# A change to a kernel

A Trainium2 kernel in Tile. Each change is traced through the code before it is run; then its result is given, and at the end why.

## The inputs

From the reference program:

~~~python
D_MODEL = 1024
BATCH = 1
SEQ = 1024
DEPTH = 1
POOL_WINDOWS = (2, 4, 8, 16)
POOL_WIDTH = D_MODEL // 2
POOL_GROUP = POOL_WIDTH // len(POOL_WINDOWS)
N_HEADS = 8
QK_NOPE = 64
QK_ROPE = 32
QK_HEAD = QK_NOPE + QK_ROPE
V_HEAD = 64
ATTN_WIDTH = N_HEADS * V_HEAD
Q_LORA = D_MODEL // 4
KV_LORA = D_MODEL // 8
MIX_WIDTH = POOL_WIDTH + ATTN_WIDTH
IN_SPLITS = (POOL_WIDTH, POOL_WIDTH, Q_LORA, KV_LORA, QK_ROPE, ATTN_WIDTH)
IN_WIDTH = sum(IN_SPLITS)
ROPE_THETA = 10000.0
Q_BLOCK = 128
EPS = 1e-6
kernel_name = "hybrid_pool_mla_adaln_encoder_layer"
_drawn_inputs = setup_inputs
def setup_inputs(seed: int = 0) -> dict:
    key = jax.random.key(seed)
    ks = jax.random.split(key, 20)
    L, D = DEPTH, D_MODEL
    nrm = lambda k, shape, fan: jax.random.normal(k, shape, jnp.float32) * fan ** -0.5
    gain = lambda k, shape: 1.0 + 0.05 * jax.random.normal(k, shape, jnp.float32)
    return {
        "x": jax.random.normal(ks[0], (BATCH, SEQ, D), jnp.float32),
        "c": jax.random.normal(ks[1], (BATCH, D), jnp.float32),
        "positions": jnp.tile(jnp.arange(SEQ, dtype=jnp.int32)[None, :], (BATCH, 1)),
        "ada_w": nrm(ks[2], (L, D, 3 * D), D) * 0.5,
        "ada_b": 0.02 * jax.random.normal(ks[3], (L, 3 * D), jnp.float32),
        "norm_g": gain(ks[4], (L, D)),
        "w_in": nrm(ks[5], (L, D, IN_WIDTH), D),
        "pool_w": nrm(ks[6], (L, len(POOL_WINDOWS), POOL_GROUP, POOL_GROUP), POOL_GROUP),
        "pool_scale": gain(ks[7], (L, POOL_WIDTH)),
        "g_q_lat": gain(ks[8], (L, Q_LORA)),
        "w_uq": nrm(ks[9], (L, Q_LORA, N_HEADS * QK_HEAD), Q_LORA),
        "g_kv_lat": gain(ks[10], (L, KV_LORA)),
        "w_ukv": nrm(ks[11], (L, KV_LORA, N_HEADS * (QK_NOPE + V_HEAD)), KV_LORA),
        "g_qnorm": gain(ks[12], (L, QK_HEAD)),
        "g_knorm": gain(ks[13], (L, QK_HEAD)),
        "w_out": nrm(ks[14], (L, MIX_WIDTH, D), MIX_WIDTH),
    }
def setup_inputs(seed=0):
    import zlib
    import numpy as np
    out = dict(_drawn_inputs(seed))
    spreads = {}
    factors = {'ada_b': 5.407,
     'norm_g': 5.913,
     'pool_scale': 8.0,
     'g_q_lat': 8.0,
     'w_uq': 4.902,
     'g_kv_lat': 8.0,
     'g_qnorm': 8.0,
     'g_knorm': 8.0}
    for name, (base, spread) in spreads.items():
        noise = np.random.default_rng([zlib.crc32(name.encode()), seed]).standard_normal(out[name].shape)
        drawn = base * np.exp(spread * noise) if base else spread * noise
        out[name] = __import__('jax').numpy.asarray(drawn.astype(out[name].dtype))
    for name, factor in factors.items():
        out[name] = (out[name] * factor).astype(out[name].dtype)
    return out
~~~

## The kernel

This version passes the check below. Parts that the changes do not touch are left out, as marked.

~~~python
from contextlib import ExitStack
import concourse.bass as bass
import concourse.tile as tile
from concourse import mybir
from concourse._compat import with_exitstack
from concourse.masks import make_identity
F32 = mybir.dt.float32
F32R = mybir.dt.float32r
F16 = mybir.dt.float16
I32 = mybir.dt.int32
AF = mybir.ActivationFunctionType
ALU = mybir.AluOpType
AX = mybir.AxisListType
PSUM = bass.MemoryType.PSUM
P = 128
S = 1024
D = 1024
NK = 8
H = 8
LAT = 416
HD = 96
HW = 97
VW = 130
EPS = 1e-6
WINDOWS = (2, 4, 8, 16)
MAGIC = 12582912.0
TWO_PI_PARTS = (6.28125, 0.001934051513671875, 1.255422830581665e-06, 2.430839973754928e-10)
INV_2PI = 0.15915494309189535
GC = 384
XH = 6
XS = (0, 1)
YX = (1, 2)
SMK = 0
SQ = 512
TBK = 4
YS = (8, 9, 10, 11, 12, 13)
NF = 6
LAG = 6
RR = (1,)
RS = 4
ONE = ()
GTG = ("xl5", "xh6", "xl6", "xh7")
RT = ("xh4", "xl4", "xh5", "xh1")
LN2 = 0.6931471805599453
SM_AB, SM_NG, SM_GL, SM_PS, SM_INV, SM_EDGE, SM_N = 0, 24, 32, 35, 39, 55, 119
@with_exitstack
def body(ctx, tc, small, cond, xT, ada_sc, ada_sh, ada_gt, w_lat, w_fm, pool_w, w_uq, w_ukv, gains, pos, w_out, out):
    nc = tc.nc
    V, A, G, T, SY = nc.vector, nc.scalar, nc.gpsimd, nc.tensor, nc.sync
    def f32(ap):
        return ap.bitcast(F32)
    cp = ctx.enter_context(tc.tile_pool(name="const", bufs=1))
    wp = ctx.enter_context(tc.tile_pool(name="wring", bufs=2))
    xp = ctx.enter_context(tc.tile_pool(name="xsplit", bufs=1))
    def const(shape, name, dt=F32):
        return cp.tile(shape, dt, tag=name, name=name)
# ... lines 57 to 69 left out
    ebias = const([P, 1], "ebias")
    V.memset(ebias, 6.0 * LN2)
    ab1 = const([P, NK], "ab1")
    a_col = const([P, NK], "a_col")
# ... lines 74 to 80 left out
    esc = const([P, 1], "esc")
    nesc = const([P, 1], "nesc")
    xh = [xp.tile([P, S], F32R, tag=f"xh{k}", name=f"xh{k}") for k in range(NK)]
    xl = [xp.tile([P, S], F32R, tag=f"xl{k}", name=f"xl{k}") for k in range(NK)]
    def mod_col(dst, w, cb):
        V.scalar_tensor_tensor(w, w, 1.0, cb, ALU.mult, ALU.mult, accum_out=dst)
    def rsqrt0(y, v):
        V.tensor_scalar(y.bitcast(I32), v.bitcast(I32), 1, None, ALU.logical_shift_right)
        V.tensor_scalar(y.bitcast(I32), y.bitcast(I32), -1.0, 1597463007.0, ALU.mult, ALU.add)
    def rsqrt_(tmp, dst, ssq, n, d):
        v, t = tmp[:, 0, :n], tmp[:, 1, :n]
        V.tensor_scalar(v, ssq, 1.0 / d, EPS, ALU.mult, ALU.add)
        rsqrt0(dst, v)
        for _ in range(3):
            V.tensor_tensor(t, dst, dst, ALU.mult)
            V.scalar_tensor_tensor(t, t, -0.5, v, ALU.mult, ALU.mult)
            V.scalar_tensor_tensor(dst, t, 1.5, dst, ALU.add, ALU.mult)
    pre = ctx.enter_context(ExitStack())
    bank = pre.enter_context(tc.tile_pool(name="psB", bufs=7, space=PSUM))
    smallp = pre.enter_context(tc.tile_pool(name="psC", bufs=1, space=PSUM))
    def bk(name):
        return bank.tile([P, 512], F32, tag="b", name=name)
    def sbk(name):
        return smallp.tile([P, 512], F32, tag="sm", name=name)
    fm_ps = {}
    def fm_weights(i):
        raw = wp.tile([P, NK, P], F32, tag="raw", name=f"fraw{i}")
        SY.dma_start(raw, w_fm[i])
        hi = wp.tile([P, NK, P], F32R, tag="whi", name=f"whi{i}")
        lo = wp.tile([P, NK, P], F32R, tag="wlo", name=f"wlo{i}")
        for k in range(NK):
            ak = a_col[:, k:k + 1]
            A.activation(hi[:, k, :], raw[:, k, :], AF.Copy, scale=ak)
            V.scalar_tensor_tensor(lo[:, k, :], raw[:, k, :], ak, f32(hi[:, k, :]), ALU.mult, ALU.subtract)
        return raw, hi, lo
    def fm_bias(i, pb):
        G.tensor_tensor(pb, pb, shift.unsqueeze(2).broadcast_to([P, NK, P]), ALU.mult)
        for n in (4, 2, 1):
            G.tensor_tensor(pb[:, :n], pb[:, :n], pb[:, n:2 * n], ALU.add)
        psb = sbk(f"psb{i}")
        T.matmul(psb[:, 0:1], pb[:, 0, :], ones[:, 0:1], start=True, stop=True)
        V.tensor_copy(bias_fm[:, i:i + 1], psb[:, 0:1])
    def fm_mm(i, hi, lo, k0=0, k1=NK):
        if k0 == 0:
            fm_ps[i] = [bk(f"fps{i}_{n}") for n in range(2)]
        ps = fm_ps[i]
        for k in range(k0, k1):
            for j, (w, x_) in enumerate(((hi, xh), (hi, xl), (lo, xh))):
                for n in range(2):
                    T.matmul(ps[n], w[:, k, :], x_[k][:, n * 512:(n + 1) * 512],
                             start=(k == 0 and j == 0), stop=(k == NK - 1 and j == 2))
        return ps
    fm_w = {}
    def fm_tile(i):
        if i not in fm_w:
            fm_w[i] = fm_weights(i)
        raw, hi, lo = fm_w.pop(i)
        if i + 1 < 12:
            fm_w[i + 1] = fm_weights(i + 1)
        ps = fm_mm(i, hi, lo)
        fm_bias(i, raw)
        return ps
    tab = ctx.enter_context(ExitStack())
    tb = tab.enter_context(tc.tile_pool(name="tab", bufs=1, side="right"))
    TA = tb.tile([P, NK, 32], F32, tag="TA", name="TA")
    TB = tb.tile([P, NK, 32], F32, tag="TB", name="TB")
    krr = tb.tile([P, NK, 32], F32, tag="krr", name="krr")
    rqk = tb.tile([P, 2, NK, H], F32, tag="rqk", name="rqk")
    up = ctx.enter_context(ExitStack())
    mp = up.enter_context(tc.tile_pool(name="mid", bufs=1, side="right"))
    lat = mp.tile([P, NK, LAT], F32, tag="lat", name="lat")
    rlat = mp.tile([P, 2, NK], F32, tag="rlat", name="rlat")
    gn = rb[:, 704:896].rearrange("p (i c) -> p i c", i=2)
    ggk = mp.tile([P, 64], F32, tag="ggk", name="ggk")
    gqr, gkr = gn[:, 0, 64:], gn[:, 1, 64:]
    KA = krr
    KB = mp.tile([P, NK, 32], F32, tag="KB", name="KB")
    pos_i = mp.tile([P, NK], I32, tag="pos_i", name="pos_i")
    posf = mp.tile([P, NK], F32, tag="posf", name="posf")
    wu_tags = ("wuqh", "wuql", "wkvh", "wkvl")
    with ExitStack() as pa:
        ap = pa.enter_context(tc.tile_pool(name="pA", bufs=1))
        cb = ap.tile([P, D], F32, tag="cb", name="cb")
        SY.dma_start(sm, small)
        SY.dma_start(cb, cond)
        A.activation(cb, cb, AF.Silu)
        wlh = [ap.tile([P, LAT], F32R, tag=f"wlh{k}", name=f"wlh{k}") for k in range(NK)]
        wll = [ap.tile([P, LAT], F32R, tag=f"wll{k}", name=f"wll{k}") for k in range(NK)]
        wlr = [ap.tile([P, LAT], F32, tag=f"wlr{k}", name=f"wlr{k}") for k in range(NK)]
        sumsq = ap.tile([P, S], F32, tag="sumsq", name="sumsq")
        a_raw = ap.tile([P, NK], F32, tag="a_raw", name="a_raw")
        sh_raw = ap.tile([P, NK], F32, tag="sh_raw", name="sh_raw")
        NT1 = 7
        lps = [bk(f"lps{t}") for t in range(NT1)]
        def lat_mm(ps, t, k, passes=(0, 1, 2)):
            ts_ = slice(t * P, (t + 1) * P)
            for i in passes:
                l, r = ((xh, wlh), (xh, wll), (xl, wlh))[i]
                T.matmul(ps[:, :LAT], l[k][:, ts_], r[k], start=(k == 0 and i == 0),
                         stop=(k == NK - 1 and i == 2))
        ascs = []
        for k in range(NK):
            pool, tag = (wp, "raw") if k in (0, 1, 6, 7) else (mp, wu_tags[k - 2])
            ascs.append(pool.tile([P, D], F32, tag=tag, name=f"asc{k}"))
        def lat_prep(k):
            xr = ap.tile([P, S], F32, tag="xr", name=f"xr{k}", bufs=3)
            asc = ascs[k]
            SY.dma_start(asc, ada_sc[k])
            if k == 0:
                V.tensor_scalar(ab1, adab_s[:, 8:16], 1.0, None, ALU.add)
            SY.dma_start(xr, xT[k])
            SY.dma_start(wlr[k], w_lat[k])
            mod_col(a_raw[:, k:k + 1], asc, cb)
            V.tensor_scalar(a_col[:, k:k + 1], a_raw[:, k:k + 1], ab1[:, k:k + 1], ng_s[:, k:k + 1],
                            ALU.add, ALU.mult)
            A.activation(xh[k], xr, AF.Copy)
            G.tensor_tensor(xl[k], xr, f32(xh[k]), ALU.subtract)
            A.activation(wlh[k], wlr[k], AF.Copy, scale=a_col[:, k:k + 1])
            V.scalar_tensor_tensor(wll[k], wlr[k], a_col[:, k:k + 1], f32(wlh[k]), ALU.mult, ALU.subtract)
            return xr
        def lat_sq(k, xr):
            if k == 0:
                A.activation(sumsq, xr, AF.Square)
            else:
                sq = ap.tile([P, S], F32, tag="sq", name=f"sq{k}", bufs=2)
                A.activation(sq, xr, AF.Square)
                for eng, c_ in ((V, slice(0, SQ)), (G, slice(SQ, S))):
                    eng.tensor_tensor(sumsq[:, c_], sumsq[:, c_], sq[:, c_], ALU.add)
        def small_loads():
            SY.dma_start(gn, gains)
            SY.dma_start(pos_i, pos)
        def tables():
            V.tensor_tensor(ggk, gn[:, 0, 0:64], gn[:, 1, 0:64], ALU.mult)
            gm = rb[:, 512:704].rearrange("p (i c) -> p i c", i=3)
            p2 = ap.tile([P, 4], F32, tag="p2", name="p2")
            for i, g_ in enumerate((ggk, gqr, gkr)):
                n = g_.shape[1]
                V.scalar_tensor_tensor(gm[:, i, :n], g_, -1.0, g_, ALU.mult, ALU.max)
                V.tensor_reduce(p2[:, i:i + 1], gm[:, i, :n], AX.X, ALU.max)
            V.tensor_scalar(p2[:, 0:3], p2[:, 0:3], 1e-15, 1e15, ALU.max, ALU.min)
            V.tensor_scalar(p2[:, 0:3].bitcast(I32), p2[:, 0:3].bitcast(I32), 0x7F800000, None, ALU.bitwise_and)
# ... lines 222 to 268 left out
        rsqrt_(ap.tile([P, 2, NK], F32, tag="rx", name="rx"), rstd, pst[:, :NK], NK, D)
# ... lines 270 to 273 left out
        for d in range(NK):
            if d < 4:
                ash = mp.tile([P, D], F32, tag=wu_tags[d], name=f"ash{d}")
            elif d < 7:
                ash = ap.tile([P, D], F32, tag="xr", name=f"ash{d}", bufs=3)
            else:
                ash = ap.tile([P, D], F32, tag="sq", name=f"ash{d}", bufs=2)
# ... lines 281 to 285 left out
        for t in range(NK):
            dg = ap.tile([P, P], F32, tag="dg", name=f"dg{t}", bufs=3)
# ... lines 288 to 295 left out
        lacc = ap.tile([P, LAT], F32, tag="lacc", name="lacc")
# ... lines 297 to 306 left out
        for t in range(NK):
            V.scalar_tensor_tensor(lat[:, t, :], lat[:, t, :], rstd[:, t:t + 1], lbias, ALU.mult, ALU.add)
            for j, (c0, c1) in enumerate(((0, 256), (256, 384))):
                jk = ap.tile([P, 256], F32, tag="ljk", name=f"ljk{t}{j}", bufs=2)
                A.activation(jk[:, :c1 - c0], lat[:, t, c0:c1], AF.Square, accum_out=lssq[:, j, t:t + 1])
        wuqh = mp.tile([P, 2, 768], F32R, tag="wuqh", name="wuqh")
        wuql = mp.tile([P, 2, 768], F32R, tag="wuql", name="wuql")
        wkvh = mp.tile([P, 1024], F32R, tag="wkvh", name="wkvh")
        wkvl = mp.tile([P, 1024], F32R, tag="wkvl", name="wkvl")
        for k in range(2):
            uqr = ap.tile([P, 768], F32, tag="xr", name=f"uqr{k}", bufs=3)
# ... lines 318 to 321 left out
        ukr = ap.tile([P, 1024], F32, tag="xr", name="ukr", bufs=3)
# ... lines 323 to 325 left out
        rsqrt_(cp.tile([P, 2, NK], F32, tag="rq", name="rq"), rlat[:, 0, :], lssq[:, 0, :], NK, 256)
        rsqrt_(cp.tile([P, 2, NK], F32, tag="rk", name="rk"), rlat[:, 1, :], lssq[:, 1, :], NK, 128)
        sqv = ap.tile([P, 512], F32, tag="sq", name="sqv", bufs=2)
# ... lines 329 to 339 left out
    qp = ctx.enter_context(tc.tile_pool(name="qkv", bufs=1, reuse_waits="tile"))
    QT = qp.tile([P, NK, H, HD], F32, tag="QT", name="QT")
    KT = qp.tile([P, NK, H, HD], F32, tag="KT", name="KT")
    VT = qp.tile([P, NK, H, VW], F16, tag="VT", name="VT")
    G.memset(VT[:, :, :, 64:65], 1.0)
    yp = [qp.tile([P, S], F32, tag="yp0", name="yp0")]
    upl = up.enter_context(tc.tile_pool(name="pU", bufs=1, side="right"))
    ssq = upl.tile([P, 2, NK, H], F32, tag="ssq", name="ssq")
    kr2 = upl.tile([P, NK], F32, tag="kr2", name="kr2")
    rkv = upl.tile([P, NK], F32, tag="rkv", name="rkv")
    V.tensor_scalar(rkv, rlat[:, 1, :], vsc, None, ALU.mult)
    def rope_key():
        V.tensor_tensor(KA, lat[:, :, 384:416], KA, ALU.mult)
        V.tensor_tensor(KB, lat[:, :, 384:416], KB, ALU.mult)
        V.tensor_tensor(krr[:, :, 0:16], KA[:, :, 0:16], KB[:, :, 16:32], ALU.subtract)
        V.tensor_tensor(krr[:, :, 16:32], KA[:, :, 16:32], KB[:, :, 0:16], ALU.add)
    def rb_mul(dst, ps):
        for n in range(2):
            V.tensor_tensor(dst[:, n * 512:(n + 1) * 512], ps[n], rb[:, n * 512:(n + 1) * 512], ALU.mult)
    def up_tr(t):
        pt = sbk(f"pt{t}")
        for j in range(3):
            T.transpose(pt[:, j * P:(j + 1) * P], lat[:, t, j * P:(j + 1) * P], ident)
        lth = upl.tile([P, 3, P], F32R, tag="lth", name=f"lth{t}", bufs=2)
        ltl = upl.tile([P, 3, P], F32R, tag="ltl", name=f"ltl{t}", bufs=2)
        p3 = pt[:, :384].rearrange("p (j c) -> p j c", j=3)
        A.activation(lth, p3, AF.Copy)
        V.tensor_tensor(ltl, p3, f32(lth), ALU.subtract)
        return lth, ltl
    def up_tok(t, lth, ltl):
        rq = rlat[:, 0, t:t + 1]
        rk = rlat[:, 1, t:t + 1]
        for n in range(2):
# ... lines 373 to 380 left out
            A.activation(pqv, pqv, AF.Square, scale=rq)
            V.tensor_reduce(ssq[:, 0, t, n * 4:n * 4 + 4], pqv, AX.X, ALU.add)
        pkv = []
        for n in range(2):
            pk = bk(f"pk{t}{n}")
            for i, (l, r) in enumerate(((lth, wkvh), (lth, wkvl), (ltl, wkvh))):
                T.matmul(pk, l[:, 2, :], r[:, n * 512:(n + 1) * 512], start=(i == 0), stop=(i == 2))
            pkv.append(pk.rearrange("p (h d) -> p h d", h=H))
        V.scalar_tensor_tensor(KT[:, t, :, 0:64], pkv[0], rk, ggk.unsqueeze(1).broadcast_to([P, H, 64]),
                               ALU.mult, ALU.mult)
        A.activation(pkv[0], pkv[0], AF.Square, scale=rk)
        V.tensor_reduce(ssq[:, 1, t, :], pkv[0], AX.X, ALU.add)
        A.activation(VT[:, t, :, 0:64], pkv[1], AF.Copy, scale=rkv[:, t:t + 1])
        V.scalar_tensor_tensor(VT[:, t, :, 65:129], pkv[1], rkv[:, t:t + 1], VT[:, t, :, 0:64],
                               ALU.mult, ALU.subtract)
        jk = upl.tile([P, 32], F32, tag="jk", name=f"jk{t}", bufs=2)
        A.activation(jk, lat[:, t, 384:416], AF.Square, accum_out=kr2[:, t:t + 1])
    def up_norm():
        V.tensor_tensor(ssq[:, 1], ssq[:, 1], kr2.unsqueeze(2).broadcast_to([P, NK, H]), ALU.add)
        tmp = upl.tile([P, 2, P], F32, tag="lth", name="rh", bufs=2)
        rsqrt_(tmp, rqk.rearrange("p a t h -> p (a t h)"), ssq.rearrange("p a t h -> p (a t h)"), 2 * NK * H, 96)
        V.tensor_scalar(rqk[:, 0], rqk[:, 0], 128.0 * HD ** -0.5, None, ALU.mult)
        V.tensor_scalar(rqk[:, 1], rqk[:, 1], ksc, None, ALU.mult)
# ... lines 404 to 409 left out
    for t in range(NK):
        if t == 2:
            fm_w[2] = fm_weights(2)
        nxt = up_tr(t + 1) if t + 1 < NK else None
        up_tok(t, *lt)
        lt = nxt
# ... lines 416 to 419 left out
    gp = ctx.enter_context(tc.tile_pool(name="gates", bufs=1, reuse_waits="tile"))
    yp += [gp.tile([P, S], F32, tag=f"yp{i}", name=f"yp{i}") for i in range(1, 4)]
    dpx = ctx.enter_context(ExitStack())
    dp = dpx.enter_context(tc.tile_pool(name="pD", bufs=1, side="right", reuse_waits="tile"))
    def pool_sums(gi, ps):
        w = WINDOWS[gi]
        u = dp.tile([P, S + 16], F32, tag="t0", name=f"u{gi}")
        G.memset(u[:, 0:8], 0.0)
        G.memset(u[:, S + 8:], 0.0)
        uc = u[:, 8:S + 8]
        rb_mul(uc, ps)
        A.activation(uc, uc, AF.Identity, bias=bias_fm[:, 2 * gi + 1:2 * gi + 2])
        s_ = gp.tile([P, S + 16], F32, tag="gT0", name=f"s{gi}_0")
        G.tensor_tensor(s_[:, 1:S + 15], u[:, 0:S + 14], u[:, 1:S + 15], ALU.add)
        lo_, m = 1, 1
        for lev in range(gi):
            n_ = gp.tile([P, S + 16], F32, tag=f"gT{1 - lev % 2}", name=f"s{gi}_{lev + 1}")
            l2, h2 = lo_ + m, S + 16 - lo_ - m
            G.tensor_tensor(n_[:, l2:h2], s_[:, l2 - m:h2 - m], s_[:, l2 + m:h2 + m], ALU.add)
            s_, lo_, m = n_, l2, m * 2
        hw = w // 2
        V.tensor_tensor(s_[:, 8:8 + hw], s_[:, 8:8 + hw], edge_s[:, gi * 16:gi * 16 + hw], ALU.mult)
        V.tensor_tensor(s_[:, S + 8 - hw:S + 8], s_[:, S + 8 - hw:S + 8],
                        edge_s[:, gi * 16 + 8:gi * 16 + 8 + hw], ALU.mult)
        sc = s_[:, 8:S + 8]
        V.scalar_tensor_tensor(sc, sc, 1.0 / w, uc, ALU.mult, ALU.subtract)
        dh = gp.tile([P, S], F32R, tag="gT2", name=f"dh{gi}")
        dl = gp.tile([P, S], F32R, tag="gT3", name=f"dl{gi}")
        A.activation(dh, sc, AF.Copy)
        V.tensor_tensor(dl, sc, f32(dh), ALU.subtract)
        return dh, dl
    def pool_map(gi, dh, dl):
        pwr = dp.tile([P, P], F32, tag="pwr", name=f"pwr{gi}")
        SY.dma_start(pwr, pool_w[gi])
        pwh = dp.tile([P, P], F32R, tag="pwh", name=f"pwh{gi}")
        pwl = dp.tile([P, P], F32R, tag="pwl", name=f"pwl{gi}")
# ... lines 456 to 464 left out
    def up_tail(t):
        V.tensor_tensor(QT[:, t], QT[:, t], rqk[:, 0, t, :].unsqueeze(2).broadcast_to([P, H, HD]), ALU.mult)
        V.tensor_tensor(KT[:, t, :, 0:64], KT[:, t, :, 0:64],
                        rqk[:, 1, t, :].unsqueeze(2).broadcast_to([P, H, 64]), ALU.mult)
        V.tensor_tensor(KT[:, t, :, 64:], krr[:, t, :].unsqueeze(1).broadcast_to([P, H, 32]),
                        rqk[:, 1, t, :].unsqueeze(2).broadcast_to([P, H, 32]), ALU.mult)
        ra = dp.tile([P, H, 32], F32, tag="ra", name=f"ra{t}")
        rbt = dp.tile([P, H, 32], F32, tag="rbt", name=f"rbt{t}")
        V.tensor_tensor(ra, QT[:, t, :, 64:], TA[:, t, :].unsqueeze(1).broadcast_to([P, H, 32]), ALU.mult)
        V.tensor_tensor(rbt, QT[:, t, :, 64:], TB[:, t, :].unsqueeze(1).broadcast_to([P, H, 32]), ALU.mult)
        V.tensor_tensor(QT[:, t, :, 64:80], ra[:, :, 0:16], rbt[:, :, 16:32], ALU.subtract)
        V.tensor_tensor(QT[:, t, :, 80:96], ra[:, :, 16:32], rbt[:, :, 0:16], ALU.add)
    pend = None
    for gi in range(4):
        if gi == 0:
            up_tail(0)
        else:
            rb_mul(yp[gi], fm_tile(2 * gi))
            A.activation(yp[gi], yp[gi], AF.Silu, bias=bias_fm[:, 2 * gi:2 * gi + 1])
        ps = fm_tile(2 * gi + 1) if gi else fm_ps[1]
        if pend is not None:
            pool_map(*pend)
        pend = (gi, *pool_sums(gi, ps))
        if gi:
            up_tail(2 * gi - 1)
# ... lines 490 to 492 left out
    def gate_tile(i, ps):
        gT[i] = gp.tile([P, S], F32, tag=f"gT{i}", name=f"gT{i}")
        rb_mul(gT[i], ps)
        A.activation(gT[i], gT[i], AF.Silu, bias=bias_fm[:, 8 + i:9 + i])
    gate_tile(0, fm_tile(8))
    ps = fm_tile(9)
    pool_map(*pend)
    gate_tile(1, ps)
    dpx.close()
    tab.close()
    dpx = ctx.enter_context(ExitStack())
    dp = dpx.enter_context(tc.tile_pool(name="pD2", bufs=1, side="right", reuse_waits="tile"))
    ep = ctx.enter_context(tc.tile_pool(name="pE", bufs=2, reuse_waits="tile"))
    qs, ks, mx = {}, {}, {}
    rs = [bk, bk]
    srcs = {}
    def src_init(b, tiles):
        srcs[b] = tiles
        for w in range(2):
            V.memset(tiles[w][:, :, :, 0:1], 0.0)
            V.memset(tiles[w][:, :, :, HW:], 0.0)
        V.memset(tiles[1][:, 0, :, 0:1], 1.0)
    def conv_hi(h, w, t0=0, t1=NK):
        V.tensor_copy(srcs[h % 2][w][:, 0, t0:t1, 1:HW], (QT, KT)[w][:, t0:t1, h, :])
    def conv_lo(h, w, eng, t0=0, t1=NK):
        s_ = srcs[h % 2][w]
        eng.tensor_tensor(s_[:, 1, t0:t1, 1:HW], (QT, KT)[w][:, t0:t1, h, :], s_[:, 0, t0:t1, 1:HW], ALU.subtract)
    def turn(h, w):
        if h == 0:
            d_ = (dp.tile([P, 2, S], F16, tag="t2", name="q0") if w == 0 else
                  dp.tile([P, 2, S], F16, tag="t3", name="k0"))
        else:
            d_ = xp.tile([P, 2, S], F16, tag=f"x{'hl'[w]}{h % 3}", name=f"{'qk'[w]}{h}")
        SY.dma_start_transpose(d_.rearrange("p a (t c) -> p (a t) c", c=P),
                               srcs[h % 2][w].rearrange("p a t c -> p (a t c)"))
        (qs, ks)[w][h] = (d_[:, 0], d_[:, 1])
    def prep_max(h, qt, n, r=None):
        if qt == 0 and n == 0:
            mx[h] = ep.tile([P, 4, 2], F32, tag="mx", name=f"mx{h}")
        ps = rs[n if r is None else r](f"rs{h}{qt}{n}")
        T.matmul(ps, qs[h][0][:HW, qt * P:(qt + 1) * P], ks[h][0][:HW, n * 512:(n + 1) * 512],
                 start=True, stop=True)
        V.tensor_reduce(mx[h][:, qt, n:n + 1], ps, AX.X, ALU.max)
    nms = {}
    def prep_nm(h):
        nms[h] = ep.tile([P, 4], F32R, tag="nm", name=f"nm{h}")
        V.tensor_reduce(nms[h], mx[h], AX.X, ALU.max, negate=True)
    def prep_row(h):
        nm = nms[h]
        ps = rs[0](f"row{h}")
        for i in range(4):
            T.matmul(ps[0:1, i * P:(i + 1) * P], nm[:, i:i + 1], identr, start=True, stop=True)
        A.activation(qs[h][0][0:1, 0:512], ps[0:1, :], AF.Copy)
    src_init(0, [dp.tile([P, 2, NK, P], F16, tag=f"t{w}", name=f"src0{w}") for w in range(2)])
    for w in (1, 0):
# ... lines 548 to 552 left out
    for j in range(8):
        ps = fm_mm(11, hi, lo, j, j + 1)
        if 2 <= j < 6:
            prep_max(0, j - 2, 0)
            prep_max(0, j - 2, 1)
        if j == 4:
            src_init(1, [xp.tile([P, 2, NK, P], F16, tag=f"x{a}3", name=f"src1{a}") for a in "hl"])
# ... lines 560 to 563 left out
        if j == 5:
            prep_nm(0)
        if j == 6:
            prep_row(0)
    fm_bias(11, raw)
    gT[3] = gp.tile([P, S], F32, tag="gT3", name="gT3")
    rb_mul(gT[3], ps)
    pre.close()
    ctx.enter_context(tc.manual_schedule())
    stp = ctx.enter_context(tc.tile_pool(name="psS", bufs=2, space=PSUM, reuse_waits="tile"))
    avp = ctx.enter_context(tc.tile_pool(name="psV", bufs=1, space=PSUM, reuse_waits="tile"))
    rsp = ctx.enter_context(tc.tile_pool(name="psR", bufs=1, space=PSUM, reuse_waits="tile"))
    rs[0] = lambda name: rsp.tile([P, 512], F32, tag="rx", name=name)
    rs[1] = lambda name: rsp.tile([P, 512], F32, tag="ry", name=name)
    jobs = [(h, st_ // 4, st_ % 4) for h in range(H) for st_ in range(8)]
    stt, pfs, pas, pts, bps = {}, {}, {}, {}, {}
    ring = [0]
    def a_tile(shape, name):
        pool, tag = ((xp, "xl5"), (xp, "xh6"), (xp, "xl6"), (xp, "xh7"),
                     (wp, "whi"), (wp, "wlo"), (wp, "whi"), (wp, "wlo"))[ring[0] % 8]
        ring[0] += 1
        return pool.tile(shape, F16, tag=tag, name=name)
    def scores(i, n):
        h, hf, j = jobs[i]
        if n == 0:
            if hf and j in RR:
                stt[i] = [rs[m](f"st{h}{hf}{j}") for m in range(2)]
            else:
                t_ = stp.tile([P, 2, 512], F32, tag="st", name=f"st{h}{hf}{j}")
                stt[i] = [t_[:, 0], t_[:, 1], t_]
        qh_, ql_ = qs[h]
        kh_, kl_ = ks[h]
        if hf == 0:
            kt = j * 2 + n
            for a, (l, r) in enumerate(((kh_, qh_), (kh_, ql_), (kl_, qh_))):
                T.matmul(stt[i][n], l[:HW, kt * P:(kt + 1) * P], r[:HW, 0:512], start=(a == 0), stop=(a == 2))
            return
        qt = 4 + j
        for a, (l, r) in enumerate(((qh_, kh_), (qh_, kl_), (ql_, kh_))):
            T.matmul(stt[i][n], l[:HW, qt * P:(qt + 1) * P], r[:HW, n * 512:(n + 1) * 512],
                     start=(a == 0), stop=(a == 2))
        if n == 0:
            bps[i] = ep.tile([P, 2], F32, tag="bp", name=f"bp{h}{j}")
        V.tensor_reduce(bps[i][:, n:n + 1], stt[i][n], AX.X, ALU.max)
        if n == 1:
            b_ = bps[i]
            V.tensor_scalar(b_[:, 0:1], b_[:, 0:1], b_[:, 1:2], nesc, ALU.max, ALU.mult)
            V.tensor_scalar(b_[:, 0:1], b_[:, 0:1], 6.0 * LN2, None, ALU.add)
    def expo(i):
        h, hf, j = jobs[i]
        pfs[i] = xp.tile([P, 2, 512], F32, tag=("xh4", "xl4", "xh5")[i % 3], name=f"p{h}{hf}{j}")
        st = stt.pop(i)
        bias = bps.pop(i)[:, 0:1] if hf else ebias
        if len(st) == 3:
            A.activation(pfs[i], st[2], AF.Exp, bias=bias, scale=esc)
        else:
            for n in range(2):
                A.activation(pfs[i][:, n], st[n], AF.Exp, bias=bias, scale=esc)
    def p_hi(i):
        h, hf, j = jobs[i]
        pas[i] = a_tile([P, 2, 2, 512], f"ph{h}{hf}{j}")
        A.activation(pas[i][:, 0], pfs[i], AF.Copy)
    def p_lo(i, eng, c_):
        eng.tensor_tensor(pas[i][:, 1, :, c_], pfs[i][:, :, c_], pas[i][:, 0, :, c_], ALU.subtract)
    def p_turn(i):
        h, hf, j = jobs[i]
        if hf:
            pts[i] = a_tile([P, 2 * NK, P], f"pt{h}{j}")
            SY.dma_start_transpose(pts[i], pas.pop(i).rearrange("p a n c -> p (a n c)"))
    avt = {}
    opair = {}
    def attend(i, n):
        h, hf, j = jobs[i]
        if j == 0 and n == 0:
            avt[0] = avp.tile([P, 2, 512], F32, tag="av", name=f"av{h}{hf}")
        def acc(qt, kt, hi, lo):
            o_ = avt[0][:, qt // 2, (qt % 2) * 256:(qt % 2) * 256 + 129]
            T.matmul(o_, hi, VT[:, kt, h, 0:129], start=kt == 0 and qt % 2 == 0, stop=False, skip_group_check=True)
            T.matmul(o_[:, 0:65], lo, VT[:, kt, h, 0:65], start=False, stop=kt == NK - 1, skip_group_check=True)
        if hf == 0:
            for qt in range(4):
                c_ = slice(qt * P, (qt + 1) * P)
                acc(qt, j * 2 + n, pas[i][:, 0, n, c_], pas[i][:, 1, n, c_])
            if n:
                pas.pop(i)
        else:
            for kt in range(4 * n, 4 * n + 4):
                acc(j, kt, pts[i][:, kt], pts[i][:, NK + kt])
    ovs = {}
    def out_copy(i):
        h, hf, _ = jobs[i]
        a4 = avt[0].rearrange("p b (i c) -> p (b i) c", i=2)
        ov = ovs[h, hf] = rb[:, hf * 512:hf * 512 + 260].rearrange("p (i c) -> p i c", i=4)
        A.activation(ov, a4[:, :, 64:129], AF.Copy)
        V.tensor_tensor(ov[:, :, 1:], a4[:, :, 0:64], ov[:, :, 1:], ALU.add)
    def out_norm(i):
        h, hf, _ = jobs[i]
        ov = ovs.pop((h, hf))
        rec = ep.tile([P, 4, 1], F32, tag="rec", name=f"rec{h}{hf}")
        V.tensor_scalar(rec, ov[:, :, 0:1], vsc, None, ALU.mult)
        V.reciprocal(rec, rec)
        if h % 2 == 0 and hf == 0:
            opair[0] = xp.tile([P, 2, 4, P], F32, tag="xl7", name=f"op{h}")
        V.tensor_tensor(opair[0][:, hf, :, (h % 2) * 64:(h % 2) * 64 + 64], ov[:, :, 1:],
                        rec.broadcast_to([P, 4, 64]), ALU.mult)
    last = []
    def out_tr(i, pt=None):
        h, hf, _ = jobs[i]
        pt = rs[0](f"yt{h}{hf}") if pt is None else pt
        for j in range(4):
            T.transpose(pt[:, j * P:(j + 1) * P], opair[0][:, hf, j, :], ident)
        c_ = slice(hf * 512, hf * 512 + 512)
        if h < H - 1:
            V.tensor_tensor(gT[h // 2][:, c_], pt, gT[h // 2][:, c_], ALU.mult)
        else:
            if hf == 0:
                last.append(dp.tile([P, S], F32, tag="t3", name="ylast"))
            V.tensor_copy(last[0][:, c_], pt)
    yh, yl = [None] * NK, [None] * NK
    yq, yk = [], []
    def y_split(k, halves=(0, 1), parts=(0, 1)):
        if not yq:
            yq.append(qp.tile([P, 6, S], F32R, tag="QT", name="yq"))
            yk.append(qp.tile([P, 6, S], F32R, tag="KT", name="yk"))
        if 0 in halves and 0 in parts and k < 6:
            t_, j = (yq, yk)[k // 3][0], 2 * (k % 3)
            yh[k], yl[k] = t_[:, j], t_[:, j + 1]
        elif 0 in halves and 0 in parts:
            pool, th, tl = ((xp, "xh0", "xl0"), (dp, "t1", "t2"))[k - 6]
            yh[k] = pool.tile([P, S], F32R, tag=th, name=f"yh{k}")
            yl[k] = pool.tile([P, S], F32R, tag=tl, name=f"yl{k}")
# ... lines 695 to 698 left out
        if 1 in parts:
            V.tensor_tensor(yl[k][:, c_], y[:, c_], f32(yh[k][:, c_]), ALU.subtract)
    ow = {}
    def out_load(d):
        raw = wp.tile([P, NK, P], F32, tag="raw", name=f"oraw{d}")
        SY.dma_start(raw, w_out[d])
        ow[d] = [raw]
    def out_split(d, halves=(0, 1), parts=(0, 1), eng=V):
        if 0 in halves and 0 in parts:
            for m, tag in enumerate(("whi", "wlo")):
                ow[d].append(xp.tile([P, NK, P], F32R, tag=f"x{'hl'[m]}{3 - d}", name=f"o{tag}{d}") if d < 2 else
                             wp.tile([P, NK, P], F32R, tag=tag, name=f"o{tag}{d}"))
        raw, hi, lo = ow[d]
        c_ = slice(halves[0] * 4, halves[-1] * 4 + 4)
        if 0 in parts:
            A.activation(hi[:, c_], raw[:, c_], AF.Copy)
        if 1 in parts:
            eng.tensor_tensor(lo[:, c_], raw[:, c_], f32(hi[:, c_]), ALU.subtract)
    gc = {}
    def gate_cols(d):
        agt = xp.tile([P, D], F32, tag=GTG[d % 4], name=f"agt{d}")
        SY.dma_start(agt, ada_gt[d])
        gc[d] = agt
    extra = {}
    XE = G
    def at(h, step, f, *a):
        extra.setdefault((h, step), []).append((f, a))
    at(4, 0, out_load, 0)
    at(4, 0, out_load, 1)
    for n in range(2):
        for part in range(2):
            for d in range(2):
                at(XH + d, XS[part] + 4 * n, out_split, d, (n,), (part,), XE)
            at(6 + n, YX[part] + 4 - 4 * n, y_split, 0, (n,), (part,))
    xr, ps = {}, {}
    def res_load(d):
        xr[d] = xp.tile([P, S], F32, tag=RT[d % 4], name=f"xres{d}")
        SY.dma_start(xr[d], xT[d])
    def new(d):
        if d % 3:
            t_ = stp.tile([P, 2, 512], F32, tag="st", name=f"ops{d}")
            ps[d] = [t_[:, 0], t_[:, 1]]
        else:
            ps[d] = [rs[n](f"ops{d}_{n}") for n in range(2)]
    def fill(d, k0, k1, ns=(0, 1)):
        hi, lo = ow[d][1:]
        for k in range(k0, k1):
            for j, (w_, y_) in enumerate(((hi, yh), (hi, yl), (lo, yh))):
                for n in ns:
                    T.matmul(ps[d][n], w_[:, k, :], y_[k][:, n * 512:(n + 1) * 512],
                             start=(k == 0 and j == 0), stop=(k == NK - 1 and j == 2))
    def out_end(d, n):
        c_ = slice(n * 512, n * 512 + 512)
        V.scalar_tensor_tensor(xr[d][:, c_], ps[d][n], gate[:, d:d + 1], xr[d][:, c_], ALU.mult, ALU.add)
        if d == NK - 1:
            SY.dma_start(out[d][:, c_], xr[d][:, c_])
        elif n:
            SY.dma_start(out[d], xr[d])
    at(7, 8, new, 0)
    for k in range(NF):
        at(7, 8 + k, fill, 0, k, k + 1)
    for k in range(1, 7):
        at(7, YS[k - 1], y_split, k)
    for i in range(len(jobs) + LAG + 1):
        live = i < len(jobs)
        h, step = i // 8, i % 8
        a_ = i - LAG
        av_ok = 0 <= a_ < len(jobs)
        do_max = live and step < 4 and h + 1 < H
        e_ = i - 1 if 0 <= i - 1 < len(jobs) else None
        if live:
            scores(i, 0)
        if do_max:
            prep_max(h + 1, step, 0, 1 if step in ONE else 0)
        if live and h + 2 < H and step < 4:
            c_ = (1 - step // 2, step % 2 * 4, step % 2 * 4 + 4)
            conv_hi(h + 2, *c_)
            conv_lo(h + 2, c_[0], G, *c_[1:])
            if step % 2:
                turn(h + 2, c_[0])
        if 0 <= a_ - 1 < len(jobs) and jobs[a_ - 1][2] == 3:
            out_norm(a_ - 1)
        if e_ is not None and jobs[e_][1] == 0:
            expo(e_)
        if 0 <= i - 2 < len(jobs):
            p_hi(i - 2)
            p_lo(i - 2, G, slice(0, GC))
        if e_ is not None and jobs[e_][1]:
            expo(e_)
        if live:
            scores(i, 1)
        if av_ok:
            attend(a_, 0)
        if 0 <= i - 3 < len(jobs):
            p_lo(i - 3, V, slice(GC, 512))
            pfs.pop(i - 3)
            p_turn(i - 3)
        if do_max:
            prep_max(h + 1, step, 1, 1)
            if step == 3:
                prep_nm(h + 1)
        if live and step == RS and h + 1 < H:
            prep_row(h + 1)
        if 0 <= a_ - 2 < len(jobs) and jobs[a_ - 2][2] == 3 and jobs[a_ - 2][0] % 2:
            out_tr(a_ - 2, None if live else stp.tile([P, 2, 512], F32, tag="st", name="yt7")[:, 0])
        if av_ok:
            attend(a_, 1)
            if jobs[a_][2] == 3:
                out_copy(a_)
        for f, a in extra.pop((min(h, H - 1), i - 8 * min(h, H - 1)), []):
            f(*a)
    assert not extra
    fill(0, NF, 7)
    out_tr(len(jobs) - 1, avp.tile([P, 2, 512], F32, tag="av", name="ytl")[:, 0])
    A.activation(gT[3], gT[3], AF.Silu, bias=bias_fm[:, 11:12])
    cb2 = dp.tile([P, D], F32, tag="t0", name="cb2")
    SY.dma_start(cb2, cond)
    A.activation(cb2, cb2, AF.Silu)
    V.tensor_tensor(gT[3], last[0], gT[3], ALU.mult)
    y_split(7)
    for d in range(2):
        res_load(d)
# ... lines 821 to 826 left out
    for d in range(NK):
        mod_col(gate[:, d:d + 1], gc.pop(d), cb2)
        if d + 4 < NK:
            gate_cols(d + 4)
        if d == 3:
            out_split(2)
    V.tensor_tensor(gate, gate, adab_s[:, 16:24], ALU.add)
    fill(1, 4, 8)
    for d in range(2, NK):
# ... lines 836 to 839 left out
        if d == 2:
# ... lines 841 to 847 left out
            continue
        for ns in ((0,), (1,)) if d == NK - 1 else ((0, 1),):
            fill(d, 0, 8, ns)
        if d + 1 < NK:
# ... lines 852 to 854 left out
_INV = [1.0, 0.5623413324356079, 0.3162277638912201, 0.17782793939113617, 0.10000000149011612,
# ... lines 856 to 858 left out
def _layout(x, c, positions, ada_w, ada_b, norm_g, w_in, pool_w, pool_scale, g_q_lat, w_uq,
            g_kv_lat, w_ukv, g_qnorm, g_knorm, w_out):
    import numpy as np
    def cols(v):
        return v.reshape(-1, P).T
    w = w_in[0]
    aw = ada_w[0]
# ... lines 866 to 893 left out
    )
    return {k: np.ascontiguousarray(v) for k, v in a.items()}
def kernel(**inputs):
    import numpy as _np
# ... lines 898 to 903 left out
    for name, a in arrays.items():
        feed[f"in_{name}"] = a
        args.append(nc.dram_tensor(f"in_{name}", a.shape, mybir.dt.from_np(a.dtype), kind="ExternalInput").ap())
    args.append(nc.dram_tensor("out_0_dram", (NK, P, S), F32, kind="ExternalOutput").ap())
    with _tile.TileContext(nc) as tc:
        body(tc, *args)
    r = _run(nc, [feed], core_ids=[0])
    return r.results[0]["out_0_dram"].reshape(D, S).T.reshape(1, S, D)
~~~

## The check

Each version is built for the chip and then run in the instruction-level simulator with its race detector on. The run must end, and the outputs must be finite and agree with the reference within bounds. A version can fail by a data race, a semaphore race, a deadlock, NaN or inf, wrong values, a read of memory that it has not written, or a refusal by the build. The simulator fills memory that was never written with NaN and refuses most reads of bytes that still belong to an earlier tile. Tile gives a tile its slot at its first write; tiles of one tag take their slots in the order in which the code first writes them, while other ready work may be reordered; a deadlock over slots is found when the kernel is built.

## Change 1, to the kernel above

~~~diff
--- before.py
+++ after.py
@@ -36,9 +36,9 @@
 YS = (8, 9, 10, 11, 12, 13)
 NF = 6
 LAG = 6
-RR = (1,)
-RS = 4
-ONE = ()
+RR = (2,)
+RSP = ((0, 1), (1, 0), (1, 1), (2, 0), (2, 1), (3, 0), (3, 1), (4, 0))
+YT = (2, 4)
 GTG = ("xl5", "xh6", "xl6", "xh7")
 RT = ("xh4", "xl4", "xh5", "xh1")
 LN2 = 0.6931471805599453
@@ -518,6 +518,8 @@
         s_ = srcs[h % 2][w]
         eng.tensor_tensor(s_[:, 1, t0:t1, 1:HW], (QT, KT)[w][:, t0:t1, h, :], s_[:, 0, t0:t1, 1:HW], ALU.subtract)
     def turn(h, w):
+        if w == 0 and h > 1:
+            G.memset(srcs[h % 2][0][:, 0, 0:4, 0:1], 0.0)
         if h == 0:
             d_ = (dp.tile([P, 2, S], F16, tag="t2", name="q0") if w == 0 else
                   dp.tile([P, 2, S], F16, tag="t3", name="k0"))
@@ -529,7 +531,7 @@
     def prep_max(h, qt, n, r=None):
         if qt == 0 and n == 0:
             mx[h] = ep.tile([P, 4, 2], F32, tag="mx", name=f"mx{h}")
-        ps = rs[n if r is None else r](f"rs{h}{qt}{n}")
+        ps = (rs[n] if r is None else r)(f"rs{h}{qt}{n}")
         T.matmul(ps, qs[h][0][:HW, qt * P:(qt + 1) * P], ks[h][0][:HW, n * 512:(n + 1) * 512],
                  start=True, stop=True)
         V.tensor_reduce(mx[h][:, qt, n:n + 1], ps, AX.X, ALU.max)
@@ -537,6 +539,11 @@
     def prep_nm(h):
         nms[h] = ep.tile([P, 4], F32R, tag="nm", name=f"nm{h}")
         V.tensor_reduce(nms[h], mx[h], AX.X, ALU.max, negate=True)
+    def turn_max(h):
+        s_ = srcs[h % 2][0]
+        V.tensor_reduce(s_[:, 0, 0:4, 0], mx[h], AX.X, ALU.max, negate=True)
+        SY.dma_start_transpose(qs[h][0][:, 0:512].rearrange("p (t c) -> p t c", c=P),
+                               s_[:, 0, 0:4, :].rearrange("p t c -> p (t c)"))
     def prep_row(h):
         nm = nms[h]
         ps = rs[0](f"row{h}")
@@ -577,16 +584,22 @@
     rs[1] = lambda name: rsp.tile([P, 512], F32, tag="ry", name=name)
     jobs = [(h, st_ // 4, st_ % 4) for h in range(H) for st_ in range(8)]
     stt, pfs, pas, pts, bps = {}, {}, {}, {}, {}
-    ring = [0]
-    def a_tile(shape, name):
-        pool, tag = ((xp, "xl5"), (xp, "xh6"), (xp, "xl6"), (xp, "xh7"),
-                     (wp, "whi"), (wp, "wlo"), (wp, "whi"), (wp, "wlo"))[ring[0] % 8]
+    rings = {"a": [0, (xp, "xl5"), (xp, "xh6"), (xp, "xl6"), (xp, "xh7"), (wp, "whi")],
+             "t": [0, (wp, "wlo"), (wp, "wlo"), (dp, "t2"), (dp, "t3")]}
+    def a_tile(r, shape, name):
+        ring = rings[r]
+        pool, tag = ring[1 + ring[0] % (len(ring) - 1)]
         ring[0] += 1
         return pool.tile(shape, F16, tag=tag, name=name)
+    alt = [0]
+    def rr(name):
+        alt[0] ^= 1
+        return rs[alt[0]](name)
     def scores(i, n):
         h, hf, j = jobs[i]
         if n == 0:
             if hf and j in RR:
+                bps[i] = ep.tile([P, 2], F32, tag="bp", name=f"bp{h}{j}")
                 stt[i] = [rs[m](f"st{h}{hf}{j}") for m in range(2)]
             else:
                 t_ = stp.tile([P, 2, 512], F32, tag="st", name=f"st{h}{hf}{j}")
@@ -602,8 +615,12 @@
         for a, (l, r) in enumerate(((qh_, kh_), (qh_, kl_), (ql_, kh_))):
             T.matmul(stt[i][n], l[:HW, qt * P:(qt + 1) * P], r[:HW, n * 512:(n + 1) * 512],
                      start=(a == 0), stop=(a == 2))
-        if n == 0:
-            bps[i] = ep.tile([P, 2], F32, tag="bp", name=f"bp{h}{j}")
+        if len(stt[i]) == 3:
+            if n:
+                bps[i] = ep.tile([P, 2], F32, tag="bp", name=f"bp{h}{j}")
+                V.tensor_reduce(bps[i][:, 0:1], stt[i][2], AX.XY, ALU.max)
+                V.tensor_scalar(bps[i][:, 0:1], bps[i][:, 0:1], nesc, 6.0 * LN2, ALU.mult, ALU.add)
+            return
         V.tensor_reduce(bps[i][:, n:n + 1], stt[i][n], AX.X, ALU.max)
         if n == 1:
             b_ = bps[i]
@@ -621,14 +638,14 @@
                 A.activation(pfs[i][:, n], st[n], AF.Exp, bias=bias, scale=esc)
     def p_hi(i):
         h, hf, j = jobs[i]
-        pas[i] = a_tile([P, 2, 2, 512], f"ph{h}{hf}{j}")
+        pas[i] = a_tile("a", [P, 2, 2, 512], f"ph{h}{hf}{j}")
         A.activation(pas[i][:, 0], pfs[i], AF.Copy)
     def p_lo(i, eng, c_):
         eng.tensor_tensor(pas[i][:, 1, :, c_], pfs[i][:, :, c_], pas[i][:, 0, :, c_], ALU.subtract)
     def p_turn(i):
         h, hf, j = jobs[i]
         if hf:
-            pts[i] = a_tile([P, 2 * NK, P], f"pt{h}{j}")
+            pts[i] = a_tile("t", [P, 2 * NK, P], f"pt{h}{j}")
             SY.dma_start_transpose(pts[i], pas.pop(i).rearrange("p a n c -> p (a n c)"))
     avt = {}
     opair = {}
@@ -669,7 +686,7 @@
     last = []
     def out_tr(i, pt=None):
         h, hf, _ = jobs[i]
-        pt = rs[0](f"yt{h}{hf}") if pt is None else pt
+        pt = rr(f"yt{h}{hf}") if pt is None else pt
         for j in range(4):
             T.transpose(pt[:, j * P:(j + 1) * P], opair[0][:, hf, j, :], ident)
         c_ = slice(hf * 512, hf * 512 + 512)
@@ -706,7 +723,7 @@
     def out_split(d, halves=(0, 1), parts=(0, 1), eng=V):
         if 0 in halves and 0 in parts:
             for m, tag in enumerate(("whi", "wlo")):
-                ow[d].append(xp.tile([P, NK, P], F32R, tag=f"x{'hl'[m]}{3 - d}", name=f"o{tag}{d}") if d < 2 else
+                ow[d].append(xp.tile([P, NK, P], F32R, tag=f"x{'hl'[m]}{d + 2}", name=f"o{tag}{d}") if d < 2 else
                              wp.tile([P, NK, P], F32R, tag=tag, name=f"o{tag}{d}"))
         raw, hi, lo = ow[d]
         c_ = slice(halves[0] * 4, halves[-1] * 4 + 4)
@@ -764,12 +781,14 @@
         h, step = i // 8, i % 8
         a_ = i - LAG
         av_ok = 0 <= a_ < len(jobs)
-        do_max = live and step < 4 and h + 1 < H
+        rsu = [RSP.index((step, p_)) if live and h + 1 < H and (step, p_) in RSP else None for p_ in range(2)]
         e_ = i - 1 if 0 <= i - 1 < len(jobs) else None
         if live:
             scores(i, 0)
-        if do_max:
-            prep_max(h + 1, step, 0, 1 if step in ONE else 0)
+        if rsu[0] is not None:
+            prep_max(h + 1, *divmod(rsu[0], 2), rr)
+            if rsu[0] == 7:
+                turn_max(h + 1)
         if live and h + 2 < H and step < 4:
             c_ = (1 - step // 2, step % 2 * 4, step % 2 * 4 + 4)
             conv_hi(h + 2, *c_)
@@ -793,14 +812,14 @@
             p_lo(i - 3, V, slice(GC, 512))
             pfs.pop(i - 3)
             p_turn(i - 3)
-        if do_max:
-            prep_max(h + 1, step, 1, 1)
-            if step == 3:
-                prep_nm(h + 1)
-        if live and step == RS and h + 1 < H:
-            prep_row(h + 1)
-        if 0 <= a_ - 2 < len(jobs) and jobs[a_ - 2][2] == 3 and jobs[a_ - 2][0] % 2:
-            out_tr(a_ - 2, None if live else stp.tile([P, 2, 512], F32, tag="st", name="yt7")[:, 0])
+        if rsu[1] is not None:
+            prep_max(h + 1, *divmod(rsu[1], 2), rr)
+            if rsu[1] == 7:
+                turn_max(h + 1)
+        y_ = next((a_ - YT[hf] for hf in (0, 1) if 0 <= a_ - YT[hf] < len(jobs) and
+                   jobs[a_ - YT[hf]][1:] == (hf, 3) and jobs[a_ - YT[hf]][0] % 2), None)
+        if y_ is not None:
+            out_tr(y_, None if live else stp.tile([P, 2, 512], F32, tag="st", name="yt7")[:, 0])
         if av_ok:
             attend(a_, 1)
             if jobs[a_][2] == 3:
~~~

### Trace

1. Hunks in the diff's order.
- Constants: `RR` goes from 1 to 2, `RS` and `ONE` go away, and `RSP` and `YT` arrive.
- `turn`: a GpSimd memset of column 0 in the query source.
- `prep_max`: `r` becomes a callable.
- `turn_max`: reduces `mx[h]` into the f16 source and transposes it by DMA into `qs[h][0][:, 0:512]`.
- `a_tile`: two rings. "a" is xl5, xh6, xl6, xh7, whi. "t" is wlo, wlo, and pD2's t2 and t3. `rr` alternates PSUM tags rx and ry.
- `scores`: one `AX.XY` reduction over a two-bank tile, and `bp` allocated at a different point.
- `p_hi`, `p_turn`: use the two rings.
- `out_tr`: takes its PSUM from `rr`.
- `out_split`: tags x2, x3 in place of x3, x2.
- Main loop: schedules for the maxima and for `out_tr`.

2. Maxima schedule. `RSP.index` at (0,1) gives 0, at (1,0) gives 1, and so on to (3,1), 6, and (4,0), 7. `divmod(.,2)` covers (qt,n) from (0,0) to (3,1), each once, and `mx[h+1]` is allocated at (0,0). All eight values exist when `turn_max(h+1)` runs at step 4. The calls for head 0 pass no `r` and still use `rs[n]`.

3. `turn_max`: does its source still hold head h+1? During head h, the conversions for h+2 write `srcs[h % 2]`, while `turn_max(h+1)` uses `srcs[(h+1) % 2]`. Its hi plane therefore still holds head h+1's queries, and columns 97 to 127 are zero from `src_init`. Only column 0 of blocks 0 to 3 changes, to the negated maximum, so the transpose rewrites rows 1 to 127 with the same values and sets row 0. The memset in `turn(h, 0)`, at step 3 of head h - 2, zeroes column 0 again. The row was f16 before as well, in `qs`. The operand is 2-byte, the destination is SBUF and the issuer is SP, as the Trainium skill's page DMA: Bandwidth & Descriptors requires for a transpose. Tile serializes transposing streams, and SP is the only issuer here. This closes.

4. `scores`. For j = 0, 1, 3 the tile has three list entries. At n = 1 the reduction of `[P,2,512]` over XY gives `[P,1]`, and the next line forms max * nesc + 6 ln 2, the former value. For j = 2, `bps[i]` is allocated at n = 0 and the two halves are joined at n = 1 as before. With two `bp` buffers, job i-2's value was consumed by `expo(i-2)` in iteration i-1. A VectorE read of PSUM is legal, with one PSUM tensor input. Closed.

5. rx and ry. The j = 2 job at step 6 takes both, and `expo` frees them in step 7. Maxima use steps 0 to 4. `out_tr` for hf 0 lands at 8h+3+2+6 = 8h+11 (step 3), and for hf 1 at 8h+7+4+6 = 8h+17 (step 1). No `rr` call falls between `scores(i,0)` and `scores(i,1)` at step 6. At i = 64 `new(0)` takes both tags; `out_tr` at 67 is not live and uses a `st` tile. Does the delayed hf 1 transpose still see its `opair`? The next `opair` is written by `out_norm` at 8h+18, after 8h+17. This holds.

6. `out_split` tags. d = 0 at head 6 takes xh2/xl2, whose last user is head 5 (5 % 3 = 2), finished at i = 47. d = 1 at head 7 takes xh3/xl3, the odd source tiles, last read by `turn_max(7)` at i = 52. The order fits.

7. The "a" ring. Job i is written at iteration i+2 and read until iteration i+6 at the latest. Its tag returns with job i+5 at iteration i+7. Each tile is 2*2*512*2 = 4096 bytes, matching the slots. Safe.

8. The "t" ring, first trips. Only hf = 1 jobs draw, four per head, so j = 0, 1 take wlo, j = 2 takes t2 and j = 3 takes t3. In head 0 job 6 writes t2 at iteration 9 and job 7 writes t3 at iteration 10. `q0` and `k0` were last read by `scores(7, 1)` at iteration 7. In a middle head, job 8h+7 fills t3 at 8h+10 and `attend` reads it at 8h+13, long before the next fill at 8h+18. No trouble there.

9. The "t" ring, last trip. Job 63 = (7,1,3) takes t3: `p_turn(63)` runs at i = 66 and `attend(63, ...)` reads `pts[63]` at i = 69. Who else takes t3? `last.append(dp.tile([P, S], F32, tag="t3", name="ylast"))`, in `out_tr` for h = 7, hf = 0. That job is 59, so a_ = 61 and i = 67. Here `dp` is the same pD2 pool, with `bufs=1`. So the first write of `ylast`, `V.tensor_copy(last[0][:, c_], pt)` at i = 67, needs the slot of `pts[63]`, whose readers are TensorE matmuls of iteration 69. Before the change t3 had been free since head 0.

10. Is that wait only a delay? After the copy on VectorE, the extras of i = 67 hold `at(7, YS[k - 1], y_split, k)` with YS[3] = 11, which is `y_split(4)`; its line `V.tensor_tensor(yl[k][:, c_], ...)` stands behind the copy in code order. On TensorE the extras of i = 68 hold `fill(0, 4, 5)`, from `at(7, 8 + k, fill, 0, k, k + 1)`, which reads `yl[4]`. The `attend(63, 0)` of i = 69 comes behind that fill.

11. The loop closes: the copy waits for `attend(63)`, `attend(63)` stands behind `fill(0,4,5)`, the fill waits for `yl[4]`, and `yl[4]` stands behind the copy. The Trainium skill's PSUM page calls VectorE's queue strict FIFO and says matmuls start and complete in program order. Only a scheduler moving this work across the copy could avoid the cycle, and `ctx.enter_context(tc.manual_schedule())` precedes this loop, which points to code order being kept. The left-out part of `y_split` does not remove the printed VectorE subtraction.

12. Weighing. The maxima, the row transpose, the PSUM alternation and the x2/x3 swap close. The t3 slot is requested for `ylast` two iterations before its earlier tile's last read, with a dependence chain back through `fill`. The forecast is a deadlock over that slot, expected at the build; the remaining doubt is how far the left-to-builder ordering could move `y_split(4)` or `attend(63)`.

Verdict before the run: it deadlocks (chance of passing: 6 in 100).

### Result

The version deadlocked.

~~~text
DeadlockException: Deadlock detected!
Tile ylast_4823 (needed by I-4824, InstTensorCopy from kernel.py::698) is waiting for a slot of tag 't3' of pool 'pD2' (bufs=1); all of that tag's slots are held by pt73_4792.
Tile agt4_4964 (needed by I-4965, InstDMACopy from kernel.py::737) is waiting for a slot of tag 'xl5' of pool 'xsplit' (bufs=1); all of that tag's slots are held by agt0_4924.
If the tiles on a line above must be live at the same time, raise bufs= for their tag or give some of them another tag.
  line 927, in kernel: with _tile.TileContext(nc) as tc:
~~~

## Trying a fix

Steps 9 to 11 found this: `ylast` waits for tag `t3` of `pD2`, whose one slot `pt73` holds. The `xl5` wait of `agt4` on `agt0` is the consequence. `ylast` needs an idle slot; `t1` is idle until `yh7`, whereas `t0` would meet `cb2`.

~~~diff
--- before.py
+++ after.py
@@ -695,5 +695,5 @@
         else:
             if hf == 0:
-                last.append(dp.tile([P, S], F32, tag="t3", name="ylast"))
+                last.append(dp.tile([P, S], F32, tag="t1", name="ylast"))
             V.tensor_copy(last[0][:, c_], pt)
     yh, yl = [None] * NK, [None] * NK
~~~

`t1` last served the even heads' key source, read by `turn(6, 1)` in head 4, so the copy at i = 67 finds it free. Its next printed tenant, `yh7`, comes after the multiply that reads `last[0]`, on which its data depends anyway. Both tiles take 4096 bytes per partition, so no space is added. The remaining risk is a left-out `t1` user or a race or wrong value that the deadlock hid; a pass is likely. Chance of passing: 88 in 100.

The patched version passed the check.

The run confirms that moving `ylast` off `t3` removes the deadlock and that no second fault hides behind it in the check; the patched version was not run on a chip. The patch cures the fault and keeps all of change 1. It gives up nothing printed: `yh7` now waits for the last read of `last[0]`. That its data depend on that multiply anyway is a guess, since the middle of `y_split` is left out.

## Why change 1 failed

The deciding rule is that a tag with `bufs=1` gives its slot to the next tile only after the readers of the earlier tile have finished; the message shows it at work. What makes the wait endless is queue order: `tc.manual_schedule()` precedes this loop and keeps code order on VectorE and TensorE.

Before the change the shared ring drew only on `xsplit` and `wring` tags, so `ylast` found `t3` free once the scores of head 0 had read `k0`.

On a chip. The build stops while the instructions are being ordered, so no program exists and nothing reaches a chip.

The trace in hindsight. The forecast was right. Step 9 decided it by asking who else takes `t3`; steps 10 and 11 supplied the way back.

The deciding steps 9 to 11 hold. Step 11 rested partly on a guess, that `manual_schedule()` keeps code order; the deadlock settles that no reordering rescued the build. Step 10 rested on the printed end of `y_split`, whose middle is left out. The exact chain back remains likely, since the message names only slots. No second fault was named; the patched version keeps the row transpose, `rr` and the x2/x3 swap, and passes.

To carry over. When a ring of tiles is moved onto a single-slot tag, list every other tile requested under that tag, including those of the drain iterations, and check whether the older tile's last reader stands, through in-order engines, behind the new tile's first write.
